# A change to a kernel

A Trainium2 kernel in raw Bass. Each change is traced through the code before it is run; then its result is given, and at the end why.

## The inputs

From the reference program:

~~~python
D_MODEL = 1024
BATCH = 1
SEQ = 256
DEPTH = 2
DEC_BATCH = 8
DEC_SEQ = 1
PAST_LEN = 2048
PAGE_SIZE = 128
D_MIX = D_MODEL
W_A = D_MIX // 2
RG_BLOCKS = 8
RG_BW = W_A // RG_BLOCKS
CONV_W = 4
RG_C = 8.0
W_B = D_MIX - W_A
HG_HEADS = 4
HG_DK = W_B // HG_HEADS
HG_DV = W_B // HG_HEADS
HK = HG_HEADS * HG_DK
HG_CHUNK = 64
D_IN = 2 * W_A + 2 * HK + 2 * W_B
D_FF = ((8 * D_MODEL // 3 + 255) // 256) * 256
N_EXPERTS = 8
TOP_K = 2
N_DENSE = (DEPTH + 1) // 2
N_MOE = DEPTH // 2
EPS = 1e-6
kernel_name = "hymba_style_rglru_hgrn2_moe_adaln_decode"
F32 = jnp.float32
_drawn_inputs = setup_inputs
def setup_inputs(seed: int = 0) -> dict:
    key = jax.random.key(seed)
    ks = iter(jax.random.split(key, 40))
    def nrm(shape, scale=1.0):
        return jax.random.normal(next(ks), shape, F32) * scale
    u = jax.random.uniform(next(ks), (DEPTH, W_A), F32, minval=0.9, maxval=0.999)
    s = u ** (1.0 / RG_C)
    rg_lambda = jnp.log(s) - jnp.log1p(-s)
    return {
        "x_prompt": nrm((BATCH, SEQ, D_MODEL)),
        "x_sample": nrm((DEC_BATCH, DEC_SEQ, D_MODEL)),
        "c_prompt": nrm((BATCH, D_MODEL)),
        "c_sample": nrm((DEC_BATCH, D_MODEL)),
        "state_rglru_h": nrm((DEPTH, DEC_BATCH, W_A)),
        "state_rglru_conv": nrm((DEPTH, DEC_BATCH, CONV_W - 1, W_A)),
        "state_hgrn": nrm((DEPTH, DEC_BATCH, HG_HEADS, HG_DK, HG_DV), 0.5),
        "mod_w": nrm((DEPTH, D_MODEL, 6 * D_MODEL), 0.5 * D_MODEL ** -0.5),
        "mod_b": nrm((DEPTH, 6 * D_MODEL), 0.02),
        "norm1_g": 1.0 + nrm((DEPTH, D_MODEL), 0.02),
        "norm2_g": 1.0 + nrm((DEPTH, D_MODEL), 0.02),
        "w_in": nrm((DEPTH, D_MODEL, D_IN), D_MODEL ** -0.5),
        "conv_w": nrm((DEPTH, CONV_W, W_A), CONV_W ** -0.5),
        "conv_b": nrm((DEPTH, W_A), 0.02),
        "rg_wa": nrm((DEPTH, RG_BLOCKS, RG_BW, RG_BW), RG_BW ** -0.5),
        "rg_ba": nrm((DEPTH, W_A), 0.02),
        "rg_wx": nrm((DEPTH, RG_BLOCKS, RG_BW, RG_BW), RG_BW ** -0.5),
        "rg_bx": nrm((DEPTH, W_A), 0.02),
        "rg_lambda": rg_lambda,
        "rg_out_g": 1.0 + nrm((DEPTH, W_A), 0.02),
        "hg_lb_logits": nrm((DEPTH, HK), 0.1),
        "hg_norm_g": 1.0 + nrm((DEPTH, W_B), 0.02),
        "w_out": nrm((DEPTH, D_MIX, D_MODEL), D_MIX ** -0.5),
        "ffn_w1": nrm((N_DENSE, D_MODEL, D_FF), D_MODEL ** -0.5),
        "ffn_w3": nrm((N_DENSE, D_MODEL, D_FF), D_MODEL ** -0.5),
        "ffn_w2": nrm((N_DENSE, D_FF, D_MODEL), D_FF ** -0.5),
        "router_w": nrm((N_MOE, D_MODEL, N_EXPERTS), D_MODEL ** -0.5),
        "moe_w1": nrm((N_MOE, N_EXPERTS, D_MODEL, D_FF), D_MODEL ** -0.5),
        "moe_w3": nrm((N_MOE, N_EXPERTS, D_MODEL, D_FF), D_MODEL ** -0.5),
        "moe_w2": nrm((N_MOE, N_EXPERTS, D_FF, D_MODEL), D_FF ** -0.5),
        "final_g": 1.0 + nrm((D_MODEL,), 0.02),
    }
def setup_inputs(seed=0):
    import zlib
    import numpy as np
    out = dict(_drawn_inputs(seed))
    spreads = {}
    factors = {'norm1_g': 2.754,
     'norm2_g': 4.389,
     'rg_ba': 8.0,
     'rg_bx': 6.847,
     'rg_out_g': 23.43,
     'hg_norm_g': 8.0,
     'final_g': 7.749}
    for name, (base, spread) in spreads.items():
        noise = np.random.default_rng([zlib.crc32(name.encode()), seed]).standard_normal(out[name].shape)
        drawn = base * np.exp(spread * noise) if base else spread * noise
        out[name] = __import__('jax').numpy.asarray(drawn.astype(out[name].dtype))
    for name, factor in factors.items():
        out[name] = (out[name] * factor).astype(out[name].dtype)
    return out
~~~

## The kernel

This version passes the check below. Parts that the changes do not touch are left out, as marked.

~~~python
import concourse.bass as bass
from concourse import mybir
from contextlib import ExitStack
D = 1024
T = 256
NS = 8
N = T + NS
P = 128
KC = D // P
L = 2
WA = 512
AC = WA // P
H = 4
# ... lines 14 to 19 left out
COND = 1 + NS
STRIP = 32
LOT = 128
MAXLOTS = NE + 2 * N // (LOT + 1)
G = F // 256
R = 9
SLAB = 2048
LEVELS = 8
def trunk(nc, a, o):
# ... lines 29 to 35 left out
    with ctx:
        def sb(name, shape, dt=fp32):
            return ctx.enter_context(nc.sbuf_tensor(name, shape, dt))
        def sem(name):
            return ctx.enter_context(nc.semaphore(name))
        ring = sb("ring", [P, R, SLAB])
        xT = sb("xT", [P, KC, N])
        h_at = nc.sbuf_base
        hT = sb("hT", [P, KC, N])
        par = sb("par", [P, 5 * P])
        modT = sb("modT", [P, L, 6 * KC, COND])
        u_at = nc.sbuf_base
        uT = sb("uT", [P, U * N])
        mixed = nc.sbuf_base
        AT = sb("AT", [P, 2, H, P])
        ATx = sb("ATx", [P, H, P])
        vtok = sb("vtok", [P, 2, H, P])
        S = sb("S", [P, NS * H, P])
# ... lines 54 to 57 left out
        yT = sb("yT", [P, KC, N])
# ... lines 59 to 62 left out
        short = nc.sbuf_base
        ar = sb("ar", [P, 7 * H * N])
# ... lines 65 to 68 left out
        before = sb("before", [P, P])
        rtr = sb("rtr", [P, KC, NE])
        rs = sb("rs", [P, N])
# ... lines 72 to 76 left out
        omlb = sb("omlb", [P, L, H])
        coef = sb("coef", [P, L, AC])
# ... lines 79 to 81 left out
        outr = [sb(f"outr{l}", [80, P]) for l in range(L)]
# ... lines 83 to 88 left out
        def split_at(name, n, offset, words):
            return [[nc.alloc_sbuf_tensor_at(f"{name}_{part}{i}", [P, words], f32r,
                                             offset=offset + 4 * words * (2 * i + x))
                     for i in range(n)] for x, part in enumerate(("hi", "lo"))]
        assert 6 * 4 * SLAB <= mixed_end - mixed
        wH, wL = split_at("slab", 3, mixed, SLAB)
        (hH,), (hL,) = split_at("tokens", 1, short + 4 * 4608, 1024)
        h2H = nc.alloc_sbuf_tensor_at("h2_hi", [P, 3, D], f32r, offset=u_at)
        h2La = nc.alloc_sbuf_tensor_at("h2_lo", [P, 2, D], f32r, offset=h_at)
        h2Lb = nc.alloc_sbuf_tensor_at("h2_lo_sample", [P, D], f32r, offset=u_at + 4 * 5184)
        sel = nc.alloc_sbuf_tensor_at("chosen", [P, 3, LOT], f32r, offset=short + 4 * 3072)
        rt_flat = nc.alloc_sbuf_tensor_at("routing", [P, 24 * 3 * NE], fp32, offset=mixed + 6 * 4 * SLAB)
        assert 6 * 4 * SLAB + 4 * 24 * 3 * NE <= mixed_end - mixed
        (aH,), (aL,) = split_at("act", 1, short, 512)
        assert 4 * (4 * SLAB + KC * N) <= kept - mixed
# ... lines 104 to 109 stand in the diff
        XA, GA, QB, FB, IB, GB = (u[:, 4 * i:4 * i + 4, :] for i in range(6))
        prow = uT[:, 0:5 * P].rearrange("p (t c) -> p t c", c=P)
        xrow = uT[:, 1024:1024 + 3 * D].rearrange("p (t c) -> p t c", c=D)
        cond = cond_flat[:, 0:KC * COND].rearrange("p (k b) -> p k b", b=COND)
        modrow = hT[:, :, :].rearrange("p c n -> p (c n)")[:, 0:512].rearrange("p (i n) -> p i n", i=2)
# ... lines 115 to 119 left out
        sqa = ar[:, 0:KC * N].rearrange("p (c n) -> p c n", n=N)
        squares = [yT, sqa, yT, sqa, yT]
        def lot(i):
            return ar[:, i * W4:(i + 1) * W4].rearrange("p (h n) -> p h n", n=N)
        xc, rg, ig, mu, g2 = (lot(i) for i in range(5))
        gt, ag = xc, rg
        yflat = yT[:, :, :].rearrange("p c n -> p (c n)")
        LD = [yflat[:, 1024 * i:1024 * (i + 1)] for i in range(2)]
        LW = [ar[:, 5 * W4 + 1024 * i:5 * W4 + 1024 * (i + 1)] for i in range(2)]
        keT = LW[1].rearrange("p (t h d) -> p t h d", t=2, h=H)
        ke = oT[:, :, :].rearrange("p h n -> p (h n)")[:, 0:1024].rearrange("p (h t) -> p h t", h=H)
        vbk = [ar[:, 2 * W4 + 512 * i:2 * W4 + 512 * (i + 1)].rearrange("p (g e) -> p g e", e=P) for i in range(2)]
        hgH, hgL = (x[:, :].rearrange("p (c j) -> p c j", j=LOT) for x in (hH, hL))
        ytok = ar[:, 1024:2048]
        sg, ac = ar[:, 2048:2560], ar[:, 2560:3072]
        gat = ar[:, 3456:3840].rearrange("p (t j) -> p t j", j=LOT)
# ... lines 136 to 141 left out
        CWW, CB, BA, BX, LAM, OG, LBL, HG, FG = 128, 160, 168, 176, 184, 192, 200, 208, 216
# ... lines 143 to 158 left out
        full = [sem(f"slot_full{i}") for i in range(R)]
        used = sem("slab_used")
# ... lines 161 to 220 left out
        s_vk = sem("v_times_k")
        s_osp = sem("o_sample_psum")
        s_os = sem("o_squared")
# ... lines 224 to 229 stand in the diff
        s_oc = sem("vector_outputs")
        s_ocp = sem("vector_outputs_transposed")
        s_or = sem("vector_output_rows")
        s_fhH = sem("h_hi")
        s_fhL = sem("h_lo")
        s_fwH = sem("ffn_slab_hi")
# ... lines 236 to 276 left out
        s_st = sem("states_stored")
# ... lines 278 to 283 left out
        class Chain:
            def __init__(self, eng, s, base=0):
                self.eng, self.s, self.n, self.base = eng, s, 0, base
            def __call__(self, ins):
                self.n += 1
                ins.then_inc(self.s, 1)
# ... lines 290 to 292 left out
        def slots(eng, i):
            def at(t):
                s = t % R
                per = len(range(s, LS, R))
                eng.wait_ge(full[s], i * (16 * per) + 16 * (LOADS[s] + t // R + 1))
# ... lines 298 to 301 left out
        def _(sp):
            loads = iter(LOAD_ORDER)
            def load(src, key):
                assert next(loads) == key
                s, n, prev = SLOT[key]
                if prev is not None:
                    sp.wait_ge(used, USED[prev])
                w = src.shape[1] * src.shape[2]
                dst = ring[:, s, 0:w].rearrange("p (k n) -> p k n", k=src.shape[1])
                sp.dma_start(dst, src).then_inc(full[s], 16)
# ... lines 312 to 331 left out
            def ffn(d0, d1):
                for d in range(d0, d1):
# ... lines 334 to 337 left out
                    else:
                        q, i = divmod(d - 2 * G, 3)
                        k0, k1 = DOWN[i]
# ... lines 341 to 362 left out
            def lot_slabs(e, i, first_lot):
# ... lines 364 to 368 left out
                for t, (kind, b, h) in enumerate(LOT_ORDER):
# ... lines 370 to 372 left out
                    elif first_lot:
                        sp.wait_ge(used, USED[HELD[s]])
# ... lines 375 to 386 left out
                    sp.dma_start(dst, src).then_inc(full[s], 16)
# ... lines 388 to 397 left out
        def _(pool):
# ... lines 399 to 417 left out
                g.tensor_copy(picks[:, j * COND:(j + 1) * COND], ident[:, j * STRIP:j * STRIP + COND])
            ch(g.iota(iota[:], pattern=[[1, P]], base=0, channel_multiplier=0,
                      allow_small_or_imprecise_dtypes=True))
            ch(g.iota(ar[:, 0:P].bitcast(i32), pattern=[[1, P]], base=0, channel_multiplier=0))
            ch(g.iota(ar[:, P:2 * P].bitcast(i32), pattern=[[0, P]], base=0, channel_multiplier=1))
            g.memset(xaP[:, :, 0:CW - 1], 0.0).then_inc(s_cst, 1)
            pool.wait_ge(s_y, L)
            g.memset(h2H[:, 2, :].bitcast(fp32), 0.0)
            g.memset(h2Lb[:, :].bitcast(fp32), 0.0).then_inc(s_h2z, 1)
            g.memset(acc[:, :, :], 0.0).then_inc(s_scd, 1)
        @block.tensor
        def _(pe):
            uses = iter(USE_ORDER)
            mm = nc.tensor.matmul
            def slab():
                s, n, _ = SLOT[next(uses)]
                pe.wait_ge(full[s], 16 * n)
                return ring[:, s, :]
# ... lines 436 to 441 left out
            def turn_rows():
                n = mods[1]
                pe.wait_ge(s_mev, n + 1)
                for c in range(2):
                    last = mm(mod_columns(n)[:, c, :], modrow[:, n % 2, c * P:(c + 1) * P], strips[:, :],
# ... lines 447 to 449 left out
            def project(count):
                for _ in range(count):
                    n = mods[0]
                    w = slab()[:, 0:2048].rearrange("p (k n) -> p k n", k=KC)
# ... lines 454 to 459 left out
                    last.then_inc(used, 1)
# ... lines 461 to 463 left out
            def project_four(g):
# ... lines 465 to 470 left out
                last.then_inc(used, 4)
# ... lines 472 to 494 left out
            def mean_square(n, chunks):
                for c in chunks:
                    pe.wait_ge(s_sq, KC * n + c + 1)
                    last = mm(ps[NORM_BANK[n]][:, 0:N], mean[D][:], squares[n][:, c, :],
                              start=(c == 0), stop=(c == KC - 1))
                if c == KC - 1:
                    last.then_inc(s_ms, 1)
# ... lines 502 to 504 left out
            def level(l, v):
# ... lines 506 to 511 left out
                if v == LEVELS:
                    for h in range(H):
                        last = mm(ps[2][:, h * P:(h + 1) * P], lw[:, h, 0:P], lw[:, h, P:T], start=True, stop=True)
                else:
                    for t in range(2):
                        for h in range(H):
                            kk = lw[:, h, t * P:(t + 1) * P] if v else FB[:, h, t * P:(t + 1) * P]
                            qq = lw[:, h, t * P:(t + 1) * P] if v else QB[:, h, t * P:(t + 1) * P]
                            last = mm(ps[2 + 2 * (v % 2) + t][:, h * P:(h + 1) * P], kk, qq, start=True, stop=True)
                last.then_inc(s_lp, 1)
            def gates(l):
# ... lines 523 to 525 left out
                for i in range(8):
                    if i >= 3:
                        pe.wait_ge(s_tg, 8 * l + i - 2)
                    if i == 2:
# ... lines 530 to 535 stand in the diff
                for g in BEFORE_IN[l]:
                    turn_four(g)
                for j in range(U):
                    if j % 2 == 0:
                        w = slab()[:, 0:SLAB].rearrange("p (k n) -> p k n", k=KC)
# ... lines 541 to 544 left out
                    ms = slice(j % 2 * P, (j % 2 + 1) * P)
                    for k in range(KC):
                        if j == 0:
                            pe.wait_ge(s_h, 2 * KC * l + k + 1)
                        last = mm(ps[U_BANKS[j % 3]][:, 0:N], w[:, k, ms], hT[:, k, :],
                                  start=(k == 0), stop=(k == KC - 1))
                    last.then_inc(s_up if j % 2 == 0 else used, 1)
# ... lines 552 to 607 left out
                for b in range(NS + 2):
                    if b < NS:
                        if b >= 2:
                            pe.wait_ge(s_vk, NS * l + b - 1)
                        for h in range(H):
                            last = mm(ps[2 + b % 2][:, h * P:(h + 1) * P],
# ... lines 614 to 616 left out
                    if b >= 2:
                        pe.wait_ge(s_vbd, NS * l + b - 1)
                        for h in range(H):
                            c = h * NS + b - 2
                            last = mm(ps[4][:, c:c + 1], S[:, (b - 2) * H + h, :],
# ... lines 622 to 626 left out
                for h in range(H):
                    last = mm(ps[h][:, 0:N], mean[P][:], yT[:, AC + h, :], start=True, stop=True)
                last.then_inc(s_oms, 1)
                for g in AT_SQUARES[l]:
                    turn_four(g)
                for g in AT_ROOTS[l]:
                    project_four(g)
# ... lines 634 to 664 stand in the diff
                    pe.wait_ge(s_fwL, d + 1)
                    if d < 2 * G:
                        g, x = divmod(d, 2)
                        if x == 0 and g >= 2:
# ... lines 669 to 675 stand in the diff
                                if d == 0 and m == 0 and k % 2 == 0:
                                    pe.wait_ge(s_fhL, k // 2 + 1)
                                last = products(ps[g % 2 * 4 + x * 2 + m][:, 0:N], w[:, k, ms], wl[:, k, ms],
                                                fhH[:, k, :], fhL[:, k, :], k == 0, k == KC - 1)
                    else:
                        q, i = divmod(d - 2 * G, 3)
                        k0, k1 = DOWN[i]
                        if i == 0:
                            if q < 2:
                                pe.wait_ge(s_fa, FC - 2 + 2 * q)
# ... lines 686 to 692 stand in the diff
                            for k in range(k0, k1):
                                last = products(ps[(q + 1) % 2 * 4 + m][:, 0:N], w[:, k - k0, ms],
                                                wl[:, k - k0, ms], faH[:, k, :], faL[:, k, :],
                                                k == 0, k == FC - 1)
                    last.then_inc(used, 1)
                    if d > 2 * G + 2 and (d - 2 * G) % 3 == 2:
                        mean_square(2, (2 * q - 2, 2 * q - 1))
                mean_square(2, range(6, KC))
            def keep_busy(bank, count):
                for _ in range(count):
                    mm(bank[:, 0:N], mean[D][:], xT[:, 0, :], start=True, stop=True)
            def turn_tokens(t):
                for q in range(2):
                    for c in range(4):
                        last = nc.tensor.transpose(ps[2 + 2 * t + q][0:ROWS[t], c * P:(c + 1) * P],
                                                   hT[:, 4 * q + c, t * P:t * P + ROWS[t]], ident[:])
                    last.then_inc(s_htp, 1)
            def route():
                pe.wait_ge(s_rtr, 16)
                pe.wait_ge(s_mod, 1 + FOURS)
                pe.wait_ge(s_or, L)
# ... lines 714 to 753 left out
            def lot_products(i):
                for t, (kind, b, h) in enumerate(LOT_ORDER):
# ... lines 756 to 782 left out
                    last.then_inc(used, 1)
# ... lines 784 to 846 left out
        def _(act_):
            A = nc.scalar.activation
# ... lines 849 to 852 left out
            A(par[:, CS:CS + 64 + KC], ps[0][:, 0:64 + KC], ACT.Copy).then_inc(s_craw, 1)
# ... lines 854 to 875 left out
            def mod_row(count):
                for n in range(rowed[0], rowed[0] + count):
                    act_.wait_ge(used, USED["mod", n])
                    A(modrow[:, n % 2, :], mod_rows(n), ACT.Copy).then_inc(s_mev, 1)
                rowed[0] += count
            def copy_rows(groups):
                for g in groups:
                    act_.wait_ge(used, USED["mod", FIRST + 4 * g + 3])
                    A(four_row(g), four_rows, ACT.Copy).then_inc(s_mev, 4)
            mod_row(2)
            act_.wait_ge(s_parT, 1)
            ch(A(par[:, 0:224], ps[1][:, 0:224], ACT.Copy))
            A(par[:, 384:640], ps[1][:, 256:512], ACT.Copy).then_inc(s_par, 1)
            for c in range(KC):
                act_.wait_ge(s_xTp, c + 1)
                A(xT[:, c, :], ps[2 + c % 4][:, 0:N], ACT.Copy).then_inc(s_xT, 1)
# ... lines 892 to 900 left out
            rsqrt(rs[:, :], ps[NORM_BANK[0]][:, 0:N]).then_inc(s_rs, 1)
# ... lines 902 to 904 left out
            def layer(l):
                if l:
                    nc.scalar.preload_act_table_set(LN_EXP)
                    act_.wait_ge(s_ms, 3 * l + 1)
                    rsqrt(rs[:, :], ps[NORM_BANK[2 * l]][:, 0:N]).then_inc(s_rs, 1)
                copy_rows(BEFORE_IN[l])
# ... lines 911 to 916 stand in the diff
                for j in range(U):
                    grp, m = ORDER[j // 4], j % 4
                    bank = ps[U_BANKS[j % 3]]
                    if j % 2 == 0:
                        act_.wait_ge(s_up, (U // 2) * l + j // 2 + 1)
                    else:
                        act_.wait_ge(used, USED["w_in", l, j // 2])
                    if grp == 0:
                        ch(A(u[:, m, T:N], bank[:, T:N], ACT.Copy))
                        A(xaP[:, m, CW - 1:], bank[:, 0:T], ACT.Copy).then_inc(s_u, 1)
                    else:
                        A(u[:, 4 * grp + m, :], bank[:, 0:N], ACT.Copy).then_inc(s_u, 1)
# ... lines 929 to 952 left out
                    if j == GATES_AFTER + 1:
# ... lines 954 to 956 left out
                        for c in range(AC):
                            ins = A(ag[:, c, :], rg[:, c, :], ACT.Exp, scale=coef[:, l, c:c + 1])
# ... lines 959 to 966 left out
                    if j == GELU_AFTER:
                        act_.wait_ge(s_gi, l + 1)
                        A(gt, gt, ACT.Tanh, scale=0.7978845608028654).then_inc(s_tge, 1)
# ... lines 970 to 974 left out
                    if j == KE_AFTER:
                        act_.wait_ge(s_b, l + 1)
                        for h in range(H):
                            ins = A(ke[:, h, :], bT[:, h, :], ACT.Exp, scale=-1.0, bias=bT[:, h, T - 1:T])
                        ins.then_inc(s_kx, 1)
                nc.scalar.preload_act_table_set(LN_EXP)
                act_.wait_ge(s_ms, 3 * l + 2)
                rsqrt(rs[:, :], ps[3][:, 0:N]).then_inc(s_rs, 1)
# ... lines 983 to 985 left out
                A(keT[:, 1], ps[5][:, :].rearrange("p (h e) -> p h e", h=H), ACT.Copy).then_inc(s_keT, 1)
# ... lines 987 to 989 left out
                A(sfin, ps[5][:, :], ACT.Copy).then_inc(s_sfs, 1)
                act_.wait_ge(s_sfs, l + 1)
                act_.dma_start(o["new_S_prompt"][l, 0].rearrange("h d e -> d h e"),
                               sfin.rearrange("p (h e) -> p h e", h=H)).then_inc(s_st, 16)
                act_.wait_ge(s_op, l + 1)
                for b in range(NS):
# ... lines 996 to 998 left out
                    for h in range(H):
                        ins = A(vbk[b % 2][:, h, :], ps[2 + b % 2][:, h * P:(h + 1) * P], ACT.Copy,
                                scale=FB[:, h, T + b:T + b + 1])
                    ins.then_inc(s_vk, 1)
                    if b == 0:
                        act_.wait_ge(s_gb, l + 1)
                        A(oT[:, 0:2, 0:T], ps[0][:, :].rearrange("p (h t) -> p h t", h=2), ACT.Copy)
                        A(oT[:, 2:4, 0:T], ps[1][:, :].rearrange("p (h t) -> p h t", h=2), ACT.Copy)
# ... lines 1007 to 1009 left out
                ch(A(oT[:, :, T:N], ps[4][:, 0:H * NS].rearrange("p (h b) -> p h b", h=H), ACT.Copy))
                A(yT[:, AC:, :], oT[:, :, :], ACT.Square).then_inc(s_os, 1)
# ... lines 1012 to 1045 stand in the diff
                for dst, r0, n_ in (
                        (o["new_h_prompt"][l, 0].rearrange("(c p) -> c p", p=P), 0, 4),
                        (o["new_h_sample"][l].rearrange("b (c p) -> (b c) p", p=P), 4, 32),
# ... lines 1049 to 1056 left out
            def first_slab(t):
                w = slots(act_, 0)(t)
                cp(wH[t][:, :], w).then_inc(s_hi, 1)
            def LN_OUT(h):
                return ar[:, h * N:(h + 1) * N]
            def ffn_slab(d):
                s_, loads, width = FFN_SLOT[d]
# ... lines 1064 to 1070 stand in the diff
                c = slice(2 * i, 2 * i + 2)
                A(fhH[:, c, :], hT[:, c, :], ACT.Copy).then_inc(s_fhH, 1)
            for d in range(2, FS):
                ffn_slab(d)
# ... lines 1075 to 1083 left out
                if d % 2 == 0 and 4 <= d <= 2 * G + 2:
                    g = d // 2 - 2
                    for m in range(2):
                        act_.wait_ge(s_fa, 2 * g + m + 1)
                        A(faH[:, 2 * g + m, :], fac[m], ACT.Copy).then_inc(s_faH, 1)
# ... lines 1089 to 1098 left out
            for n in range(6):
                t, q = divmod(n, 2)
                act_.wait_ge(s_htp, n + 1)
                A(h2H[0:ROWS[t], t, q * 512:(q + 1) * 512], ps[2 + n][0:ROWS[t], :], ACT.Copy).then_inc(s_htk, 1)
# ... lines 1103 to 1111 left out
            def outputs(n):
                act_.wait_ge(used, n * LS + SLABS)
                for m in range(2):
                    cp(ytok[:, m * 512:(m + 1) * 512], ps[4 + m][:, :]).then_inc(s_yt, 1)
            def lot_act(i, first):
                slot = slots(act_, i)
                for t in range(first, LS):
                    w = slot(t)
                    act_.wait_ge(used, i * LS + SLABS + t - 2)
                    cp(wH[t % 3][:, :], w).then_inc(s_hi, 1)
                    if t == 3:
                        outputs(i)
                    if t in FORM_AT:
                        b = FORM_AT[t]
                        act_.wait_ge(used, i * LS + SLABS + LAST_SLAB[0, b] + 1)
# ... lines 1127 to 1153 left out
            act_.wait_ge(s_ms, 3 * L + 1)
            rsqrt(rs[:, :], ps[NORM_BANK[2 * L]][:, 0:N]).then_inc(s_rs, 1)
            for n in range(6):
# ... lines 1157 to 1159 left out
                A(yrow[0:ROWS[t], t, qs], ps[2 + n % 2][0:ROWS[t], :], ACT.Copy).then_inc(s_fr, 1)
# ... lines 1161 to 1169 left out
            act_.wait_ge(s_st, 3 * 16 * L)
            act_.wait_ge(s_st2, 2 * 16 * L)
        @block.vector
        def _(dve):
            V = nc.vector
            ch = Chain(dve, c_dve)
            tt, ts, stt = V.tensor_tensor, V.tensor_scalar, V.scalar_tensor_tensor
# ... lines 1177 to 1195 left out
            tt(sm[:, 2, 4:8], l1, sm[:, 6, 0:4], ALU.subtract).then_inc(s_dve0, 1)
# ... lines 1197 to 1222 left out
            def mod_four(g):
# ... lines 1224 to 1228 left out
                for c in range(2):
                    ins = tt(out[:, :, c, :], src[:, c], wide(bias[:, :, c], COND), ALU.add)
                ins.then_inc(s_mod, 1)
# ... lines 1232 to 1259 left out
            def layer(l):
# ... lines 1261 to 1268 left out
                for h in range(H):
                    ins = ts(FB[:, h, :], FB[:, h, :], omlb[:, l, h:h + 1], lb[:, l, h:h + 1], ALU.mult, ALU.add)
# ... lines 1271 to 1278 left out
                for h in range(H):
                    ins = V.tensor_tensor_scan(bT[:, h, :], ones[:, 0:1].broadcast_to([P, T]), oT[:, h, 0:T],
                                               0.0, ALU.mult, ALU.add)
                ins.then_inc(s_b, 1)
                dve.wait_ge(s_b, l + 1)
                def diff(v):
# ... lines 1285 to 1291 left out
                    tt(d4[:, :, 0, :], midb, b4[:, :, 0, :], ALU.subtract).then_inc(s_ld, 1)
                def take(v):
# ... lines 1294 to 1300 left out
                    for t in range(2):
                        ins = V.copy_predicated(AT[:, t], mask[:, v, :].unsqueeze(1).broadcast_to([P, H, P]),
                                                ps[2 + 2 * (v % 2) + t][:, :].rearrange("p (h t) -> p h t", h=H))
                    ins.then_inc(s_lc, 1)
                def level(v):
# ... lines 1306 to 1312 left out
                    for h in range(H):
# ... lines 1314 to 1316 left out
                        ins = tt(w4[:, h, :, 0, :], d4[:, h, :, 0, :], ks[:, :, 0, :], ALU.mult)
                    ins.then_inc(s_lw, 1)
# ... lines 1319 to 1341 left out
                for j in range(CW):
# ... lines 1343 to 1346 left out
                    ins = tt(xs, tmp, other, ALU.add)
                    if j < CW - 1:
                        ch(ins)
                ins.then_inc(s_xc, 1)
# ... lines 1351 to 1363 left out
                stt(mu, g2, 1.0, mu, ALU.add, ALU.mult).then_inc(s_m2, 1)
# ... lines 1365 to 1370 left out
                for c in range(AC):
                    ins = V.tensor_tensor_scan(hh[:, c, 0:T], ag[:, c, 0:T], ig[:, c, 0:T], 0.0,
                                               ALU.mult, ALU.add)
                ch(ins)
                h0 = par[:, SH + P * l:SH + P * l + 32].rearrange("p (b c) -> p c b", c=AC)
# ... lines 1376 to 1378 left out
                V.tensor_copy(oc[:, 4:36].rearrange("p (b c) -> p c b", c=AC), hh[:, :, T:N]).then_inc(s_oc, 1)
                dve.wait_ge(s_u, U * l + 16)
                ch(tt(gt, GA, GA, ALU.mult))
                ch(ts(gt, gt, 0.044715, 1.0, ALU.mult, ALU.add))
                tt(gt, gt, GA, ALU.mult).then_inc(s_gi, 1)
# ... lines 1384 to 1388 left out
                ch(stt(gt, gt, 1.0, GA, ALU.add, ALU.mult))
                ch(stt(gt, gt, 0.5, hh, ALU.mult, ALU.mult))
                tt(g2, gt, gt, ALU.mult).then_inc(s_zs, 1)
                level(7)
                level(8)
                take(LEVELS)
                dve.wait_ge(s_kx, l + 1)
# ... lines 1396 to 1403 stand in the diff
                dve.wait_ge(s_gb, l + 1)
                for h in range(H):
                    ts(GB[:, h, :], GB[:, h, :], 0.5, par[:, HG + 4 * l + h:HG + 4 * l + h + 1],
# ... lines 1407 to 1410 left out
                for b in range(NS):
                    dve.wait_ge(s_vk, NS * l + b + 1)
                    for h in range(H):
                        i = b * H + h
                        ins = stt(S[:, i, :], S[:, i, :], fs[:, h, b:b + 1], vbk[b % 2][:, h, :], ALU.mult, ALU.add)
# ... lines 1416 to 1433 stand in the diff
                        dve.wait_ge(used, W_OUT[l] + c // 2 + 1)
                    if c >= 2:
                        dve.wait_ge(s_x1, KC * l + c - 1)
                    ins = residual(l, 0, c, ps[c % 4])
                    ins.then_inc(s_x1, 1)
                dve.wait_ge(s_x1, KC * (l + 1))
# ... lines 1440 to 1442 left out
                    V.memset(ps[0][:, 0:4 * NE], 0.0).then_inc(s_lgz, 1)
                    V.memset(gatT, 0.0).then_inc(s_gT, 1)
                modulate(l, 1, G2)
# ... lines 1446 to 1452 stand in the diff
                for c in (2 * q, 2 * q + 1):
                    if c >= 2:
                        dve.wait_ge(s_fx, c - 1)
                    residual(0, 1, c, ps[(q + 1) % 2 * 4 + c % 2]).then_inc(s_fx, 1)
            layer(0)
            for i in range(4):
# ... lines 1459 to 1464 stand in the diff
                ffn_slab(d)
                if d % 2 and d <= 2 * G + 1:
                    g = d // 2 - 1
                    dve.wait_ge(used, FFN + 2 * g + 2)
# ... lines 1469 to 1473 left out
                if d % 2 == 0 and 4 <= d <= 2 * G + 2:
                    g = d // 2 - 2
                    for m in range(2):
                        dve.wait_ge(s_faH, 2 * g + m + 1)
                        tt(faL[:, 2 * g + m, :], fac[m], faH[:, 2 * g + m, :].bitcast(fp32), ALU.subtract)\
# ... lines 1479 to 1492 left out
            def split_lot_slab(i, t):
                w = slots(dve, i)(t)
                dve.wait_ge(s_hi, i * LS + t + 1)
                tt(wL[t % 3][:, :], w, wH[t % 3][:, :].bitcast(fp32), ALU.subtract).then_inc(s_lo, 1)
# ... lines 1497 to 1506 left out
            tt(rt[:, 19, :, 0], TOP[:, :, 1], TOP[:, :, 0], ALU.subtract).then_inc(s_red, 1)
# ... lines 1508 to 1526 left out
            def choice(step):
                for t in range(3):
                    W0, S1 = gat[:, t, :], stmp[:, t, :]
                    if step == 0:
                        ts(W0, iota[:, 0:LOT], gsl[:, t, 0:1], None, ALU.is_equal)
                        ins = ts(S1, iota[:, 0:LOT], gsl[:, t, 1:2], None, ALU.is_equal)
                    elif step == 1:
                        ins = tt(sel[:, t, :], W0, S1, ALU.add)
                    elif step == 2:
                        ins = ts(W0, W0, wts[:, t, 0:1], None, ALU.mult)
                    else:
                        ins = stt(W0, S1, wts[:, t, 1:2], W0, ALU.mult, ALU.add)
                if step == 3:
                    ins = ts(gsl[:, :, :], gsl[:, :, :], float(-LOT), None, ALU.add)
# ... lines 1541 to 1545 left out
            for q in range(2):
                for t in range(3):
                    dve.wait_ge(s_htk, 2 * t + q + 1)
                    qs = slice(q * 512, (q + 1) * 512)
                    tt(h2L[t][0:ROWS[t], qs], ps[2 + 2 * t + q][0:ROWS[t], :],
                       h2H[0:ROWS[t], t, qs].bitcast(fp32), ALU.subtract).then_inc(s_h2L, 1)
# ... lines 1552 to 1577 left out
            def lot_dve(i, first):
                for t in range(first, LS):
# ... lines 1580 to 1582 left out
                    if t in FORM_AT:
                        b = FORM_AT[t]
                        dve.wait_ge(s_mus, i * NB + b + 1)
                        dve.wait_ge(used, i * LS + SLABS + LAST_SLAB[1, b] + 1)
# ... lines 1587 to 1594 left out
                    if t in DOWN_AT:
                        b = DOWN_AT[t]
                        dve.wait_ge(s_aH, i * NB + b + 1)
                        tt(aL[:, 0:WIDE[b]], TURNED[b][:, 0:WIDE[b]], aH[:, 0:WIDE[b]].bitcast(fp32),
                           ALU.subtract).then_inc(s_aL, 1)
# ... lines 1600 to 1626 left out
            dve.wait_ge(s_rs, 3 * L + 1)
            for c in range(KC):
                stt(hT[:, c, :], xT[:, c, :], par[:, FG + c:FG + c + 1], rs[:, :], ALU.mult, ALU.mult)\
# ... lines 1630 to 1632 left out
DOWN = ((0, 8), (8, 16), (16, 22))
# ... lines 1634 to 1639 left out
BEFORE_IN = ((), (6, 7))
FOUR_AFTER = ({11: 0, 17: 1}, {11: 8})
AT_STATE = ((2,), ())
# ... lines 1643 to 1656 stand in the diff
LEVEL_AFTER = {9: 0, 11: 1, 13: 2, 14: 3, 15: 4, 17: 5, 18: 6, 20: 7, 21: 8}
V_AFTER = {19: 0, 20: 1}
EXP_AFTER = {9: 1, 10: 2, 12: 3, 13: 4, 14: 5, 16: 6, 18: 7, 19: 8}
# ... lines 1660 to 1663 left out
def _orders():
# ... lines 1665 to 1668 left out
    for l in range(L):
# ... lines 1670 to 1672 left out
        mixer += mods(AT_STATE[l] + AT_SQUARES[l] + AT_ROOTS[l]) + [("w_out", l, g) for g in range(4)]
# ... lines 1674 to 1680 left out
LOAD_ORDER, USE_ORDER = _orders()
USED = {key: n + 1 for n, key in enumerate(USE_ORDER)}
SLABS = len(USE_ORDER)
SLOT = {key: (n % R, n // R + 1, LOAD_ORDER[n - R] if n >= R else None) for n, key in enumerate(LOAD_ORDER)}
# ... lines 1685 to 1688 left out
FFN_SLOT = [SLOT["ffn", d][0:2] + (SLAB if d < 2 * G else 256 * (DOWN[(d - 2 * G) % 3][1] - DOWN[(d - 2 * G) % 3][0]),)
# ... lines 1690 to 1721 left out
def kernel(**inputs):
# ... lines 1723 to 1726 left out
    arrays, ins, outs = {}, {}, {}
    for name in _INS:
        x = np.ascontiguousarray(inputs[name])
        arrays[f"in_{name}"] = x
        ins[name] = nc.dram_tensor(f"in_{name}", x.shape, mybir.dt.from_np(x.dtype), kind="ExternalInput").ap()
    for name, shape in _OUTS:
        outs[name] = nc.dram_tensor(f"out_{name}", shape, mybir.dt.float32, kind="ExternalOutput").ap()
# ... lines 1734 to 1736 left out
~~~

## The check

Each version is built for the chip and then run in the instruction-level simulator with its race detector on. The run must end, and the outputs must be finite and agree with the reference within bounds. A version can fail by a data race, a semaphore race, a deadlock, NaN or inf, wrong values, a read of memory that it has not written, or a refusal by the build. The simulator fills memory that was never written with NaN and refuses most reads of bytes that still belong to an earlier tile.

## Change 1, to the kernel above

~~~diff
--- before.py
+++ after.py
@@ -104,6 +104,10 @@
         fhH, fhL, faH, faL = (nc.alloc_sbuf_tensor_at(name, [P, n, N], f32r, offset=at_) for name, n, at_ in (
             ("h_hi", KC, mixed + 16 * SLAB), ("h_lo", KC, h_at), ("ffn_act_hi", FC, u_at),
             ("ffn_act_lo", FC, short)))
+        yoH, yoL, woA, woB = (nc.alloc_sbuf_tensor_at(name, shape, f32r, offset=at_) for name, shape, at_ in (
+            ("y_hi_part", [P, KC, N], h_at), ("y_lo_part", [P, KC, N], mixed),
+            ("w_out_even", [P, 2, SLAB], u_at), ("w_out_odd", [P, 2, SLAB], short + 4 * KC * N)))
+        assert 4 * KC * N <= 4 * (5 * H * P) and KC * N + 2 * SLAB <= 7 * H * N - 512
         ps = [ctx.enter_context(nc.psum_tensor(f"ps{i}", [P, 512], fp32)) for i in range(8)]
         TURNED = [ps[6][:, :]] * (NB - 1) + [ps[1][:, 256:512]]
         u = uT[:, :].rearrange("p (c n) -> p c n", n=N)
@@ -224,6 +228,11 @@
         s_oms = sem("o_mean_square")
         s_ors = sem("o_rsqrt")
         s_y = sem("y_ready")
+        s_yr = sem("y_first_half_ready")
+        s_yoH = sem("y_hi_part")
+        s_yoL = sem("y_lo_part")
+        s_woH = sem("w_out_hi")
+        s_woL = sem("w_out_lo")
         s_wp = sem("w_out_psum")
         s_x1 = sem("residual_chunk")
         s_x = sem("x_updated")
@@ -530,6 +539,10 @@
                         pe.wait_ge(s_mod, MODS_BEFORE_GATES[l])
                     mm(ps[GATE_BANKS[i % 3]][:, 0:N], gw[:, i % 2, i // 2, :], xc[:, i // 2, :],
                        start=True, stop=True).then_inc(s_gp, 1)
+            def products(out, x, xl, w, wl, start, stop):
+                mm(out, x, w, start=start, stop=False)
+                mm(out, x, wl, start=False, stop=False)
+                return mm(out, xl, w, start=False, stop=stop)
             def layer(l):
                 for g in BEFORE_IN[l]:
                     project_four(g)
@@ -634,31 +647,36 @@
                     turn_four(g)
                 pe.wait_ge(s_oc, l + 1)
                 nc.tensor.transpose(ps[4][0:80, 0:P], outc[:, :], ident[:]).then_inc(s_ocp, 1)
-                pe.wait_ge(s_y, l + 1)
-                for g in range(4):
-                    w = slab()[:, 0:2048].rearrange("p (k n) -> p k n", k=KC)
-                    for m in range(2):
-                        c = 2 * g + m
-                        if c >= 4:
-                            pe.wait_ge(s_x1, KC * l + c - 3)
-                        for k in range(KC):
-                            last = mm(ps[c % 4][:, 0:N], w[:, k, m * P:(m + 1) * P], yT[:, k, :],
-                                      start=(k == 0), stop=(k == KC - 1))
-                        if m == 0:
-                            last.then_inc(s_wp, 1)
-                    last.then_inc(used, 1)
-                    if g:
-                        mean_square(2 * l + 1, (2 * g - 2, 2 * g - 1))
+                pe.wait_ge(s_ors, l + 1)
+                w = [slab() for _ in range(4)]
+                parts = [[(woA, woB)[g % 2][:, x, :].rearrange("p (k n) -> p k n", k=KC) for x in range(2)]
+                         for g in range(4)]
+                def out_products(c, k0, k1):
+                    hi, lo = parts[c // 2]
+                    ms = slice(c % 2 * P, (c % 2 + 1) * P)
+                    for k in range(k0, k1):
+                        last = products(ps[c % 4][:, 0:N], hi[:, k, ms], lo[:, k, ms], yoH[:, k, :], yoL[:, k, :],
+                                        k == 0, k == KC - 1)
+                    return last
+                for c in range(4):
+                    pe.wait_ge(s_yoL, 2 * l + 1)
+                    pe.wait_ge(s_woL, 4 * l + c // 2 + 1)
+                    out_products(c, 0, AC)
+                for c in range(KC):
+                    if c < 4:
+                        pe.wait_ge(s_yoL, 2 * l + 2)
+                    else:
+                        pe.wait_ge(s_x1, KC * l + c - 3)
+                        pe.wait_ge(s_woL, 4 * l + c // 2 + 1)
+                    out_products(c, AC if c < 4 else 0, KC).then_inc(used if c % 2 else s_wp, 1)
+                    if c % 2 and c > 1:
+                        mean_square(2 * l + 1, (c - 3, c - 2))
                 mean_square(2 * l + 1, range(6, KC))
                 if l == 0:
                     for g in BEFORE_FFN:
                         project_four(g)
                     for g in BEFORE_FFN:
                         turn_four(g)
-            def products(out, x, xl, w, wl, start, stop):
-                mm(out, x, w, start=start, stop=False)
-                mm(out, x, wl, start=False, stop=False)
-                return mm(out, xl, w, start=False, stop=stop)
             def dense():
                 for d in range(FS):
                     slab()
@@ -669,7 +687,7 @@
                             pe.wait_ge(s_fa, 2 * g - 2)
                         if x == 0 and g == 1:
                             pe.wait_ge(s_mod, MODS_BEFORE_FFN)
-                        w, wl = (y[d % 2][:, :].rearrange("p (k n) -> p k n", k=KC) for y in (wH, wL))
+                        w, wl = (y[(d + 1) % 2][:, :].rearrange("p (k n) -> p k n", k=KC) for y in (wH, wL))
                         for m in range(2):
                             ms = slice(m * P, (m + 1) * P)
                             for k in range(KC):
@@ -686,7 +704,7 @@
                             else:
                                 pe.wait_ge(s_fx, 2 * q - 2)
                         pe.wait_ge(s_faL, k1)
-                        w, wl = (y[d % 2][:, 0:(k1 - k0) * 256].rearrange("p (k n) -> p k n", k=k1 - k0)
+                        w, wl = (y[(d + 1) % 2][:, 0:(k1 - k0) * 256].rearrange("p (k n) -> p k n", k=k1 - k0)
                                  for y in (wH, wL))
                         for m in range(2):
                             ms = slice(m * P, (m + 1) * P)
@@ -911,6 +929,12 @@
                 def store_states(l, i):
                     act_.dma_start(o["new_S_sample"][l, 2 * i:2 * i + 2].rearrange("b h d e -> d (b h) e"),
                                    S[:, 2 * i * H:(2 * i + 2) * H, :]).then_inc(s_st if i < 2 else s_st2, 16)
+                def out_slab(g):
+                    s_, loads, _ = SLOT["w_out", l, g]
+                    act_.wait_ge(full[s_], 16 * loads)
+                    if g >= 2:
+                        act_.wait_ge(used, USED["w_out", l, g - 2])
+                    A((woA, woB)[g % 2][:, 0, :], ring[:, s_, 0:SLAB], ACT.Copy).then_inc(s_woH, 1)
                 def level_exp(v):
                     act_.wait_ge(s_ld, LEVELS * l + v)
                     A(LD[v % 2], LD[v % 2], ACT.Exp).then_inc(s_le, 1)
@@ -1012,34 +1036,43 @@
                 copy_rows(AT_SQUARES[l])
                 act_.wait_ge(s_vbd, NS * (l + 1))
                 store_states(l, NS // 2 - 1)
+                act_.wait_ge(s_yr, l + 1)
+                A(yoH[:, 0:AC, :], yT[:, 0:AC, :], ACT.Copy).then_inc(s_yoH, 1)
+                out_slab(0)
                 nc.scalar.preload_act_table_set(LN_EXP)
                 act_.wait_ge(s_oms, l + 1)
                 for h in range(H):
                     ch(A(LN_OUT(h), ps[h][:, 0:N], ACT.Ln, bias=eps[:, 0:1]))
                 A(ar[:, 0:W4], ar[:, 0:W4], ACT.Exp, scale=-0.5).then_inc(s_ors, 1)
+                act_.wait_ge(s_st, 3 * 16 * (l + 1))
+                out_slab(1)
+                act_.wait_ge(s_y, l + 1)
+                A(yoH[:, AC:, :], yT[:, AC:, :], ACT.Copy).then_inc(s_yoH, 1)
                 copy_rows(AT_ROOTS[l])
                 act_.wait_ge(s_ocp, l + 1)
                 A(outr[l][:, :], ps[4][0:80, 0:P], ACT.Copy).then_inc(s_or, 1)
                 if l:
                     vector_stores(l)
-                if l == 0:
-                    act_.wait_ge(s_st, 3 * 16)
-                    ffn_slab(0)
                 for c in range(KC):
+                    if c in (1, 3):
+                        out_slab(2 + c // 2)
                     act_.wait_ge(s_x1, KC * l + c + 1)
                     square(2 * l + 1, c)
-                    if l == 0 and c == SECOND_SLAB:
+                    if l == 0 and c == FIRST_SPLIT:
                         act_.wait_ge(s_st2, 2 * 16)
-                        ffn_slab(1)
+                        ffn_slab(0)
                 nc.scalar.preload_act_table_set(LN_EXP)
                 if l:
                     act_.wait_ge(s_st, 3 * 16 * L)
                     act_.wait_ge(s_st2, 2 * 16 * L)
+                    act_.wait_ge(used, USED["w_out", 1, 3])
                     for t in range(2):
                         first_slab(t)
                 act_.wait_ge(s_ms, 3 * l + 3)
                 rsqrt(rs[:, :], ps[NORM_BANK[2 * l + 1]][:, 0:N]).then_inc(s_rs, 1)
                 if l == 0:
+                    act_.wait_ge(used, USED["w_out", 0, 3])
+                    ffn_slab(1)
                     copy_rows(BEFORE_FFN)
             def vector_stores(l):
                 act_.wait_ge(s_or, l + 1)
@@ -1064,7 +1097,7 @@
                 act_.wait_ge(full[s_], 16 * loads)
                 if d >= 2:
                     act_.wait_ge(used, FFN + d - 1)
-                A(wH[d % 2][:, 0:width], ring[:, s_, 0:width], ACT.Copy).then_inc(s_fwH, 1)
+                A(wH[(d + 1) % 2][:, 0:width], ring[:, s_, 0:width], ACT.Copy).then_inc(s_fwH, 1)
             layer(0)
             for i in range(4):
                 act_.wait_ge(s_h, KC + 2 * i + 2)
@@ -1396,8 +1429,9 @@
                 tt(ke, ke, FB[:, :, 0:T], ALU.mult).then_inc(s_ke, 1)
                 dve.wait_ge(s_rs, 3 * l + 2)
                 for c in range(AC):
-                    stt(yT[:, c, :], gt[:, c, :],
-                        par[:, OG + 4 * l + c:OG + 4 * l + c + 1], rs[:, :], ALU.mult, ALU.mult)
+                    ins = stt(yT[:, c, :], gt[:, c, :],
+                              par[:, OG + 4 * l + c:OG + 4 * l + c + 1], rs[:, :], ALU.mult, ALU.mult)
+                ins.then_inc(s_yr, 1)
                 dve.wait_ge(s_tgb, l + 1)
                 ins = stt(GB, oT[:, :, :], 1.0, GB, ALU.add, ALU.mult)
                 ins.then_inc(s_gb, 1)
@@ -1416,18 +1450,31 @@
                     ins.then_inc(s_vbd, 1)
                 for g in AT_SQUARES[l]:
                     mod_four(g)
+                def out_low(half):
+                    dve.wait_ge(s_yoH, 2 * l + half + 1)
+                    k = slice(half * AC, (half + 1) * AC)
+                    tt(yoL[:, k, :], yT[:, k, :], yoH[:, k, :].bitcast(fp32), ALU.subtract).then_inc(s_yoL, 1)
+                def out_slab(g):
+                    dve.wait_ge(s_woH, 4 * l + g + 1)
+                    w_ = (woA, woB)[g % 2]
+                    tt(w_[:, 1, :], ring[:, SLOT["w_out", l, g][0], 0:SLAB], w_[:, 0, :].bitcast(fp32), ALU.subtract)\
+                        .then_inc(s_woL, 1)
+                out_low(0)
+                out_slab(0)
                 dve.wait_ge(s_ors, l + 1)
                 ch(tt(yT[:, AC:, :], oT[:, :, :], ar[:, 0:W4].rearrange("p (h n) -> p h n", n=N), ALU.mult))
                 tt(yT[:, AC:, :], yT[:, AC:, :], GB, ALU.mult).then_inc(s_y, 1)
+                dve.wait_ge(s_y, l + 1)
+                out_low(1)
+                out_slab(1)
                 for g in AT_ROOTS[l]:
                     mod_four(g)
                 dve.wait_ge(s_mod, MODS_NEEDED[l][2])
-                if l == 0:
-                    dve.wait_ge(s_y, 1)
-                    ffn_slab(0)
                 for c in range(KC):
-                    if l == 0 and c == SECOND_SLAB + 2:
-                        ffn_slab(1)
+                    if c in (2, 4):
+                        out_slab(1 + c // 2)
+                    if l == 0 and c == FIRST_SPLIT + 2:
+                        ffn_slab(0)
                     if c % 2 == 0:
                         dve.wait_ge(s_wp, 4 * l + c // 2 + 1)
                     else:
@@ -1446,7 +1493,7 @@
             def ffn_slab(d):
                 s_, _, width = FFN_SLOT[d]
                 dve.wait_ge(s_fwH, d + 1)
-                tt(wL[d % 2][:, 0:width], ring[:, s_, 0:width], wH[d % 2][:, 0:width].bitcast(fp32),
+                tt(wL[(d + 1) % 2][:, 0:width], ring[:, s_, 0:width], wH[(d + 1) % 2][:, 0:width].bitcast(fp32),
                    ALU.subtract).then_inc(s_fwL, 1)
             def ffn_residual(q):
                 dve.wait_ge(used, FFN + 2 * G + 3 * q + 3)
@@ -1459,6 +1506,7 @@
                 dve.wait_ge(s_fhH, i + 1)
                 c = slice(2 * i, 2 * i + 2)
                 tt(fhL[:, c, :], hT[:, c, :], fhH[:, c, :].bitcast(fp32), ALU.subtract).then_inc(s_fhL, 1)
+            ffn_slab(1)
             for g in BEFORE_FFN:
                 mod_four(g)
             for d in range(2, FS):
@@ -1643,14 +1691,14 @@
 AT_SQUARES = ((3,), ())
 AT_ROOTS = ((4,), (9,))
 BEFORE_FFN = (5,)
-ROW_HOME = ("vtok", "vtok", "hT", "hT", "hT", "ar", "ar", "ar", "vtok", "hT")
+ROW_HOME = ("vtok", "vtok", "hT", "ar", "ar", "ar", "ar", "ar", "vtok", "ar")
 COLUMN_BANK = (7, 7, 6, 6, 6, 6, 6, 6, 7, 6)
 MODS_BEFORE_IN = (1, 9)
 MODS_BEFORE_GATES = (2, 10)
 MODS_BEFORE_V = (3, 10)
 MODS_BEFORE_FFN = 7
 MODS_NEEDED = ((1, 6, 6), (7, 11, 11))
-SECOND_SLAB = 3
+FIRST_SPLIT = 5
 U_BANKS = (0, 1, 6)
 GATE_BANKS = (4, 5, 7)
 GATES_AFTER = 12
~~~

### Trace

1. Hunks in order.
 - Allocation: `yoH` at `h_at`, `yoL` at `mixed`, `woA` at `u_at`, `woB` at `short + 4 * KC * N`.
 - Semaphores: `s_yr`, `s_yoH`, `s_yoL`, `s_woH`, `s_woL`.
 - PE: `products` moves up; the w_out loop becomes split products on `ps[0..3]` in two halves.
 - PE dense: `wH/wL` index becomes `(d + 1) % 2`.
 - ACT: `out_slab(g)`, two `yoH` copies, a moved `s_st` wait, `ffn_slab(0)` at c = 5, `ffn_slab(1)` after the rsqrt, and the same index flip.
 - DVE: `s_yr`, `out_low`, `out_slab`, later `ffn_slab` calls, index flip.
 - Constants: `ROW_HOME` groups 3, 4, 9 move from "hT" to "ar"; `FIRST_SPLIT = 5`.

2. Extents, in fp32 words per partition. `KC*N` = 2112, `H*N` = 1056, `SLAB` = 2048.
 - `yoL`: `mixed` 0..2112, inside AT, ATx and vtok (1024 + 512 + 1024 = 2560).
 - `woA`: `uT` 0..4096, hi in 0..2048 and lo in 2048..4096.
 - `woB`: `ar` 2112..6208, below 7392 - 512 = 6880.
 - `yoH`: exactly `hT`.
 Both asserts hold: 8448 <= 10240 and 6208 <= 6880.

3. Products. `products(ps, hi, lo, yoH, yoL, ...)` gives hi*yoH, hi*yoL, lo*yoH. The stationary operand is the weight slice of 128 columns, the moving one has 264 columns, so the output fits one bank. All four operands are f32r tensors written under those names by ACT or DVE. For c = 0..3, k = 0..3 opens the bank with start at k = 0 and k = 4..7 continues it; the four open groups are in four different banks. The Trainium skill's rule about two open groups in one bank is not touched. For c = 4..7, `s_x1 >= 8l + c - 3` covers the bank's residual read. Closed.

4. Can the new handshakes form a cycle?
 - PE c = 0, 1 need `s_woL` 1; c = 2, 3 need 2, which DVE gives after `s_y`. `s_y` needs `s_ors`, which needs `s_oms`, already sent by PE.
 - ACT `out_slab(2)` at c = 1 waits for `USED["w_out", l, 0]`, given by PE's c = 1. DVE `out_slab(2)` at c = 2 waits for `s_woH` 4l+3. PE c = 4 then sees `s_woL` 4l+3.
 - ACT `out_slab(3)` at c = 3 waits for slab 1's use, given by PE's c = 3; ACT has seen only `s_x1` 3, and DVE has done c = 0..2. DVE calls it at c = 4.
 - `mean_square` at PE c = 3 wants squares 0 and 1, at c = 5 squares 2 and 3, at c = 7 squares 4 and 5; ACT gives each without needing a later PE product.
 - `used` rises once for each odd c, in slab order, four in all.
 - `last` is not read after the loop; `mean_square` has its own. No cycle.

5. Feed-forward slabs. With the flip, d = 0 uses `wH[1], wL[1]` at `mixed` 4096..8192 and d = 1 uses 0..4096. d = 0 overlaps S (2560..6656), whose stores are awaited by `s_st >= 48` and `s_st2 >= 32`. d = 1 overlaps `yoL`, and ACT waits for `USED["w_out", 0, 3]` before its write; DVE follows by `s_fwH` 2. DVE's `ffn_slab(0)` at c = 7 waits for `s_fwH` 1, sent by ACT after `s_x1` 6, already reached. PE, ACT and DVE use the same flipped index. Closed.

6. `yoL` over AT and vtok, layer l. DVE's `out_low(0)` waits for `s_yoH` 2l+1. ACT sends that after `s_op >= l + 1` and `s_vbd >= NS*(l+1)`, so the prompt attention reads are over. `out_low(1)` reads yT after `dve.wait_ge(s_y, l + 1)`. Closed.

7. `woB` over `ar`. vbk occupies 2112..3136, and its DVE readers are closed by `s_vbd`. ACT also waits for all three `s_st` stores, 48(l+1), before `out_slab(1)`; the Trainium skill says a full DMA count means all data has landed, and no fourth increment of `s_st` per layer is printed. The place of `four_row` in "ar" is left out; the assert leaves its last 512 words free. Squares use 0..2112, clear of `woB`.

8. `woA` over `uT`: earlier readers. It covers XA, GA, QB and FB up to word 4096. Act's scale reads of FB and the vector update end before `s_vbd`; gate and gelu reads of GA precede `s_yr`. GB starts at 5280, so it is untouched when DVE still multiplies it for `s_y`. The PE's sample reads of QB precede ACT's copy of `ps[4]`; that copy's wait is left out.

9. `woA` over `uT`: later writers. Does any other engine write `uT` while PE uses it? `h2H` is `[P, 3, D]` at `u_at`, so `h2H[:, 2, :]` is words 2048..3072. The Pool block runs `pool.wait_ge(s_y, L)` and then `g.memset(h2H[:, 2, :].bitcast(fp32), 0.0)`. The diff has no Pool hunk.
 In the passing code w_out read weights from `ring`, activations from yT, so `uT` was dead once `s_y` reached 2. Now `woA[:, 1, :]` is words 2048..4096, and the memset covers its first half, chunks k = 0..3 of the low part.

10. Timeline in layer 1. DVE's `out_slab(0)` writes `woA[:, 1, :]`, then `tt(yT[:, AC:, :], ..., GB, ...).then_inc(s_y, 1)` takes `s_y` to 2. Pool is released there. PE reads the slab-0 low part at c = 0, 1 after `s_yoL >= 3` and `s_woL >= 5`, unordered with the memset. Then at c = 2 DVE's `out_slab(2)` writes the low part again, waiting for `s_woH` 7, and PE reads k = 0..3 of it at c = 4, 5. None of these waits names `s_h2z`, and Pool waits for nothing from PE. So a Pool write and a PE read, and a Pool write and a DVE write, share bytes with no order between them. The words would also lose their low part, a small error only. `h2Lb` at 5184..6208 misses `woA`.

11. ACT's own later writes to h2H follow `s_htp`, which comes from PE transposes after w_out, so they are ordered. `sel` and the token splits in `ar` come after routing. No other unordered writer outside the Pool block appears in the printed lines.

12. Weighing. Build limits and waits look satisfied, and step 4 finds no cycle. The Pool zero fill released by `s_y` in layer 1 is unordered against the `w_out` low part at `uT` 2048..3072 on every schedule, and the detector should report it. Values would be barely altered, so the race comes before any value fault. Forecast: a data race.

Verdict before the run: it fails with a data race (chance of passing: 4 in 100).

### Result

The version read memory that it had not written, or went out of bounds.

~~~text
RuntimeError: Attempt to read data for sbuf tensor w_out_even_70 (id: 69) accessed memory that's potentially conflicting with
  - h2_hi_57 (line 96, 
~~~

## Trying a fix

Steps 9 and 10 found it: `w_out_even` is `woA`, `h2_hi` is `h2H`, and Pool's zero fill starts once `s_y` reaches `L`. The message is cut after line 96. Pool must wait for `USED["w_out", 1, 3]`; this also frees every other new operand.

~~~diff
--- before.py
+++ after.py
@@ -431,5 +431,5 @@
             ch(g.iota(ar[:, P:2 * P].bitcast(i32), pattern=[[0, P]], base=0, channel_multiplier=1))
             g.memset(xaP[:, :, 0:CW - 1], 0.0).then_inc(s_cst, 1)
-            pool.wait_ge(s_y, L)
+            pool.wait_ge(used, USED["w_out", 1, 3])
             g.memset(h2H[:, 2, :].bitcast(fp32), 0.0)
             g.memset(h2Lb[:, :].bitcast(fp32), 0.0).then_inc(s_h2z, 1)
~~~

`used` reaches that count after PE's last w_out product, which itself follows `s_y`, the DVE low parts and the last `GB` read. Later increments of `used` come from PE in order. The zero fills come later, but their readers have `s_h2z` and `s_scd`. No printed w_out work waits for either, so a deadlock is unlikely. Races at left-out places, hidden by the stop in layer 1, are the main risk. Chance of passing: 83 in 100.

The patched version passed the check.

The run confirms that the one changed wait clears the refusal and leaves no other fault in the check; the patched version was not run on a chip. The patch cures the fault and keeps all of change 1. It gives up the overlap of the zero fills with the w_out products. For `woA` alone, `USED["w_out", 1, 2]` would be enough. That the fills' readers wait for `s_h2z` and `s_scd` was a guess at left-out lines.

## Why change 1 failed

The rule that decides is the checker's: most reads of bytes that still belong to another tensor are refused. Before the change, w_out read `ring` and `yT`, so it had no use for `uT` once `s_y` reached 2, and that protected the zero fill. A chip could be harmed too: engines are synchronised only by semaphores, so low weights can become zero or the zero fill can be overwritten. The size of the error was not measured.

The trace in hindsight. Steps 9 and 10 reached the right bytes and the missing order. The wrong step is 12, "the detector should report it". It assumed that an unordered pair must surface as a race and did not ask which test meets it first. The two accesses use two tensor names over the same bytes, and once the memset lands between a write of `woA[:, 1, :]` and a product that reads words 2048 to 3071, the refusal applies. Step 10 had this order in hand: PE reads k = 0..3 at c = 0, 1 for slab 0 and at c = 4, 5 for slab 2. The "small error only" of step 10 and step 12's values "barely altered" weighed the numbers and overlooked the refusal.

Step 11's "No other unordered writer" outside the Pool block agrees with the pass of the patched version, which changed only Pool's wait.

To carry over. When a change gives a dead region a new tensor, recheck every later writer of those bytes in unchanged blocks, whose wait may mark the end of the old use only. If that writer uses another tensor name and can land between the new tensor's write and its read, a refused read can come ahead of a race report.
